# A change to a kernel

A Trainium2 kernel in Tile for eight cores. Each change is traced through the code before it is run; then its result is given, and at the end why.

## The inputs

From the reference program:

~~~python
D_MODEL = 2048
BATCH = 1
SEQ = 256
DEPTH = 2
N_MIXERS = 2
N_CONV_LAYERS = (DEPTH + 1) // 2
N_SB_LAYERS = DEPTH // 2
N_HEADS = 16
HEAD_DIM = D_MODEL // N_HEADS
CONV_WIDTH = 31
FFN_CONV_WIDTH = 3
D_FF = 5632
BLOCK_Q = 128
RMS_EPS = 1e-6
LN_EPS = 1e-5
kernel_name = "hybrid_conformer_stickbreaking_convffn_adaln"
_drawn_inputs = setup_float32
def setup_float32(seed: int = 0) -> dict:
    key = jax.random.key(0)
    ks = jax.random.split(key, 24)
    D, F = D_MODEL, D_FF
    nrm = jax.random.normal
    f32 = jnp.float32
    return {
        'x': nrm(ks[0], (BATCH, SEQ, D), f32),
        'c': nrm(ks[1], (BATCH, D), f32),
        'mix_norm_g': 1.0 + 0.01 * nrm(ks[2], (DEPTH, D), f32),
        'mix_mod_w': nrm(ks[3], (DEPTH, D, 3 * D), f32) * (0.5 * D ** -0.5),
        'mix_mod_b': 0.01 * nrm(ks[4], (DEPTH, 3 * D), f32),
        'cv_pw1_w': nrm(ks[5], (N_CONV_LAYERS, D, 2 * D), f32) * D ** -0.5,
        'cv_pw1_b': 0.01 * nrm(ks[6], (N_CONV_LAYERS, 2 * D), f32),
        'cv_dw_w': nrm(ks[7], (N_CONV_LAYERS, CONV_WIDTH, D), f32) * CONV_WIDTH ** -0.5,
        'cv_dw_b': 0.01 * nrm(ks[8], (N_CONV_LAYERS, D), f32),
        'cv_ln_g': 1.0 + 0.01 * nrm(ks[9], (N_CONV_LAYERS, D), f32),
        'cv_ln_b': 0.01 * nrm(ks[10], (N_CONV_LAYERS, D), f32),
        'cv_pw2_w': nrm(ks[11], (N_CONV_LAYERS, D, D), f32) * D ** -0.5,
        'cv_pw2_b': 0.01 * nrm(ks[12], (N_CONV_LAYERS, D), f32),
        'sb_qkv_w': nrm(ks[13], (N_SB_LAYERS, D, 3 * D), f32) * D ** -0.5,
        'sb_o_w': nrm(ks[14], (N_SB_LAYERS, D, D), f32) * D ** -0.5,
        'ffn_norm_g': 1.0 + 0.01 * nrm(ks[15], (DEPTH, D), f32),
        'ffn_mod_w': nrm(ks[16], (DEPTH, D, 3 * D), f32) * (0.5 * D ** -0.5),
        'ffn_mod_b': 0.01 * nrm(ks[17], (DEPTH, 3 * D), f32),
        'ffn_up_w': nrm(ks[18], (DEPTH, D, 2 * F), f32) * D ** -0.5,
        'ffn_dw_w': nrm(ks[19], (DEPTH, FFN_CONV_WIDTH, 2 * F), f32) * FFN_CONV_WIDTH ** -0.5,
        'ffn_dw_b': 0.01 * nrm(ks[20], (DEPTH, 2 * F), f32),
        'ffn_down_w': nrm(ks[21], (DEPTH, F, D), f32) * F ** -0.5,
        'final_norm_g': 1.0 + 0.01 * nrm(ks[22], (D,), f32),
    }
def setup_float32(seed=0):
    import zlib
    import numpy as np
    out = dict(_drawn_inputs(seed))
    spreads = {}
    factors = {'mix_norm_g': 8.0,
     'mix_mod_b': 5.209,
     'cv_pw1_b': 8.0,
     'cv_dw_b': 8.0,
     'cv_ln_g': 8.0,
     'cv_ln_b': 21.606,
     'cv_pw2_b': 8.0,
     'ffn_norm_g': 8.0,
     'ffn_mod_b': 5.09,
     'ffn_dw_b': 8.0,
     'final_norm_g': 32.481}
    for name, (base, spread) in spreads.items():
        noise = np.random.default_rng([zlib.crc32(name.encode()), seed]).standard_normal(out[name].shape)
        drawn = base * np.exp(spread * noise) if base else spread * noise
        out[name] = __import__('jax').numpy.asarray(drawn.astype(out[name].dtype))
    for name, factor in factors.items():
        out[name] = (out[name] * factor).astype(out[name].dtype)
    return out
def setup_inputs():
    return {k: jnp.asarray(v).astype(jnp.bfloat16) for k, v in setup_float32(0).items()}
~~~

## The kernel

This version passes the check below. Parts that the changes do not touch are left out, as marked.

~~~python
import math
import ml_dtypes
import numpy as np
from concourse import bass, mybir
BF = mybir.dt.bfloat16
F32 = mybir.dt.float32
AF = mybir.ActivationFunctionType
OP = mybir.AluOpType
AX = mybir.AxisListType
ALL = [list(range(8))]
D = 2048
RMS_EPS = 1e-6
# ... lines 13 to 42 left out
        tc.manual_schedule(engines={eng.PE, eng.DVE, eng.Activation, eng.Pool, eng.SP}),
    ):
        Kernel(tc, nc, ins, out, cp, wp, ap, tp, pp).run()
class Kernel:
    def __init__(self, tc, nc, ins, out, cp, wp, ap, tp, pp):
        self.tc, self.nc, self.ins, self.out = tc, nc, ins, out
        self.cp, self.wp, self.ap, self.tp, self.pp = cp, wp, ap, tp, pp
        self.wd, self.wbytes, self.wlast = [], 0, None
    def mm(self):
        return self.pp.tile([128, 512], F32, name="mm", tag="mm", bufs=4)
    def cv(self):
        return self.pp.tile([128, 512], F32, name="cv", tag="cv", bufs=2)
    def ms(self):
        return self.pp.tile([128, 512], F32, name="ms", tag="ms", bufs=2)
    def junk(self, n):
        p = self.cv()
        for _ in range(n):
            self.nc.tensor.matmul(p[:, 0:128], self.eyeb, self.eyeb, start=True, stop=True)
    def wdma(self, dst, src):
        ins = self.nc.sync.dma_start(out=dst, in_=src).ins
        size = 2
        for d in dst.shape:
            size *= d
        self.wbytes += size
        while len(self.wd) > 1 and self.wd[0][1] <= self.wbytes - WINDOW:
            self.wlast = self.wd.pop(0)[0]
        if self.wlast is not None:
            self.tc.add_manual_dep(
                ins,
                self.wlast.name,
                mybir.DependencyInfo(mybir.DependencyClass.Sync, mybir.DependencyReason.DATA),
# ... lines 74 to 86 stand in the diff
        self.setup()
        evs = []
        evs = [self.ap.tile([128, 8, ZW // 2], F32, name=f"evz{h}") for h in range(2)]
        self.evz = [evs, evs]
        self.evv = [self.ap.tile([128, 8, 256], BF, name=f"evv{h}") for h in range(2)]
# ... lines 92 to 103 left out
    def gather(self, dst, src, a2a=False, cols=None):
        dst = dst if cols is None else dst[:, :, 0:cols]
        s = self.cc.sems[self.nsem]
        self.nsem += 1
        if a2a:
            inc = self.cc.remote_dma_broadcast_einops(dst[:], src, remote_sem=s, rearrange="R p S f -> S p R f")
        else:
            inc = self.cc.remote_dma_broadcast_einops(dst[:], src, remote_sem=s, repeat="R p f -> S p R f")
        self.cc.wait_inc(s, inc, acquire=[dst[:]])
    def setup(self):
        nc, ins, cp = self.nc, self.ins, self.cp
# ... lines 115 to 117 left out
        self.pid = nc.sync.partition_id()
# ... lines 119 to 123 left out
        cstb = cp.tile([128, 3, 128], BF, name="cst_sb")
        a = nc.scalar
        a.dma_start(out=cstb[:], in_=cst[:].rearrange("p (a b) -> p a b", a=3))
        self.x_in = cp.tile([128, 2, 256], BF, name="x_in")
        a.dma_start(out=self.x_in[:], in_=ins["x"][0].rearrange("(h p) c -> p h c", p=128))
        G1 = cp.tile([10, 256], BF, name="G1")
        G2 = cp.tile([31, 256], BF, name="G2")
        G3 = cp.tile([13, 256], BF, name="G3")
        S3 = self.ap.tile([8, 2, 704], BF, name="S3", tag="rsend", bufs=2)
        g = nc.gpsimd
        mb = lambda n, p: ins[n].rearrange("l (j c) -> l j c", c=2048)[:, :, bass.ds(p * 256, 256)]
        a.dma_start(out=G2[:, :], in_=ins["cv_dw_w"][0])
        a.dma_start(out=G1[8:10, :], in_=ins["mix_norm_g"][:, :])
        g.dma_start(out=G1[0:6, :], in_=mb("mix_mod_b", gpid))
        g.dma_start(out=G1[6:8, :], in_=ins["cv_pw1_b"][0].rearrange("(j c) -> j c", c=2048)[:, bass.ds(gpid * 256, 256)])
        gv = lambda n: ins[n].rearrange("r (g c) -> r g c", g=2)[:, :, bass.ds(gpid * 704, 704)]
        g.dma_start(
            out=S3[0:6, :, :],
            in_=ins["ffn_dw_w"].rearrange("l k (g c) -> (l k) g c", g=2)[:, :, bass.ds(gpid * 704, 704)],
        )
# ... lines 144 to 159 stand in the diff
        nc.tensor.transpose(p[:, 0:16], S1[:], self.eyeb[0:16, 0:16])
        nc.scalar.activation(self.sc[:], p[:, 0:16], AF.Silu)
        f = cp.tile([128, 2, 128], F32, name="cst_f")
        nc.vector.tensor_copy(f[:], cstb[:, 0:2, :])
        self.eye, self.tri = f[:, 0, :], f[:, 1, :]
        self.oneb = cp.tile([128, 1], BF, name="oneb")
        nc.vector.memset(self.oneb[:], 1.0)
        self.ones = cp.tile([128, 128], F32, name="ones")
        nc.vector.memset(self.ones[:], 1.0)
        self.dn = [self.wp.tile([128, 6, 1024], BF, name=f"dn{q}") for q in range(2)]
        self.act = self.ap.tile([128, 6, 256], BF, name="act")
        for t in (*self.dn, self.act):
            nc.gpsimd.memset(t[64:128, 5, :], 0.0)
        self.xs = cp.tile([128, 2, 256], F32, name="xs")
        for h in range(2):
            p = self.pp.tile([128, 256], BF, name="trp", tag="ms", bufs=2)
            for t in range(2):
                nc.tensor.transpose(p[:, t * 128 : t * 128 + 128], self.x_in[:, h, t * 128 : t * 128 + 128], self.eyeb)
            nc.vector.tensor_copy(self.xs[:, :, h * 128 : h * 128 + 128], p[:].rearrange("p (t f) -> p t f", t=2))
        self.V1 = cp.tile([128, 2, 10], F32, name="V1")
        self.V2 = cp.tile([128, 2, 31], F32, name="V2")
# ... lines 181 to 187 stand in the diff
        self.wsum = cp.tile([128, 2, 11], F32, name="wsum")
    def rows(self, G, n, V, scale):
        p = self.pp.tile([128, 2, 64], BF, name="trp", tag="ms", bufs=2)
        for t in range(2):
            self.nc.tensor.transpose(p[:, t, 0:n], G[:, t * 128 : t * 128 + 128], self.eyeb[0:n, 0:n])
        self.nc.vector.tensor_scalar(out=V[:], in0=p[:, :, 0:n], scalar1=scale, scalar2=None, op0=OP.mult)
    def diag(self, out, col, e):
        if e == 0:
            self.nc.vector.tensor_scalar(out=out, in0=self.eyeb, scalar1=col, scalar2=None, op0=OP.mult)
        elif e == 1:
            self.nc.scalar.activation(out, self.eyeb, AF.Copy, scale=col)
        else:
            self.nc.gpsimd.tensor_scalar(out=out, in0=self.eyeb, scalar1=col, scalar2=None, op0=OP.mult)
    def make_dg31(self, lo, hi, engines):
        for n, i in enumerate(range(lo, hi)):
            self.diag(self.dg31[:, i, :], self.V2[:, i // 31, i % 31 : i % 31 + 1], engines[n % len(engines)])
    def load_v3(self):
        nc = self.nc
        S3 = self.S3
        comb = self.cp.tile([8, 2, 64], BF, name="comb")
        nc.vector.tensor_copy(comb[:], S3[:, :, 256:320])
        p = self.pp.tile([128, 11, 8], BF, name="trp", tag="ms", bufs=2)
        for m in range(11):
            pair, gv = divmod(m, 2)
            c = pair * 128 if pair < 2 else 320 + (pair - 2) * 128
            src = comb[:].rearrange("r g c -> r (g c)") if m == 10 else S3[:, gv, c : c + 128]
            nc.tensor.transpose(p[:, m, :], src, self.eyeb[0:8, 0:8])
        nc.vector.tensor_copy(self.V3[:], p[:])
        for l in range(2):
# ... lines 217 to 235 stand in the diff
        for j in parts:
            w = self.mod_w.pop((s, j))
            for t in range(2):
                c = j * 2 + t
                for k in range(16):
# ... lines 241 to 243 left out
        V, b0 = (self.V1, 3 * (s // 2)) if s % 2 == 0 else (self.V, 3 * (s // 2))
        lo, hi = min(parts), max(parts) + 1
        m = self.cp.tile([128, 6], F32, name=f"mod{s}_{lo}")
        nc.vector.tensor_tensor(
            out=m[:, lo * 2 : hi * 2].rearrange("p (j t) -> p j t", t=2),
            in0=p[:, lo * 2 : hi * 2].rearrange("p (j t) -> p j t", t=2),
            in1=V[:, :, b0 + lo : b0 + hi].rearrange("p t j -> p j t"),
            op=OP.add,
        )
        return m
    def mod_A(self, s, m):
        g = self.V1[:, :, 8 + s // 2] if s % 2 == 0 else self.V[:, :, 6 + s // 2]
        A = self.cp.tile([128, 2], F32, name=f"A{s}")
        self.nc.vector.scalar_tensor_tensor(
# ... lines 258 to 278 stand in the diff
        self.nc.vector.tensor_scalar(
            out=payf[:, 130:131], in0=p[:, 0:1], scalar1=1.0 / D, scalar2=RMS_EPS / 8, op0=OP.mult, op1=OP.add
        )
    def rsqrt(self, x, side=None):
        v = self.nc.vector
        y = self.tp.tile([128, 3], F32, name="rsy")
        t = self.tp.tile([128, 3], F32, name="rst")
        xh = self.tp.tile([128, 1], F32, name="rsx")
# ... lines 287 to 290 left out
        v.tensor_scalar(out=xh[:], in0=x[:], scalar1=0.5, scalar2=None, op0=OP.mult)
        v.tensor_scalar(
            out=y[:, 0:1].bitcast(I32), in0=t[:, 0:1].bitcast(I32), scalar1=-1, scalar2=0x5F3759DF, op0=OP.mult, op1=OP.add
        )
        for i in range(2):
            yi, ti = y[:, i : i + 1], t[:, i + 1 : i + 2]
            v.scalar_tensor_tensor(out=ti, in0=yi, scalar=xh[:], in1=yi, op0=OP.mult, op1=OP.mult)
            if i == 0 and side:
                side()
            v.scalar_tensor_tensor(out=y[:, i + 1 : i + 2], in0=ti, scalar=1.5, in1=yi, op0=OP.subtract, op1=OP.mult)
        return y[:, 2:3]
    def rstd_a(self, s, h):
        ss = self.tp.tile([128, 1], F32, name="ss")
        self.nc.vector.tensor_reduce(out=ss[:], in_=self.evz[s % 2][h][:, :, 130], axis=AX.X, op=OP.add)
        return self.rsqrt(ss)
    def rstd_b(self, y):
        nc = self.nc
        p = self.ms()
        nc.tensor.matmul(p[:, 0:128], y.to_broadcast([128, 128]), self.eye, start=True, stop=True)
        r = self.ap.tile([128, 128], F32, name="rbc", tag="rbc", bufs=3)
        nc.scalar.copy(r[:], p[:, 0:128])
        return r
    def proj(self, s, h, lhs):
        p = self.mm()
        n = 129 if h == 0 else 128
        ev = self.evz[s % 2][h][:].bitcast(BF)
        for k in range(16):
            r, t = divmod(k, 2)
# ... lines 319 to 333 stand in the diff
        self.ffn(1)
    def load_pw1(self):
        w = self.ins["cv_pw1_w"][0]
        self.pw1 = [self.load_cols(w, self.pid * 256 + 2048 * j) for j in range(2)]
    def conformer(self):
        nc = self.nc
        self.load_up(0)
        self.load_down(0)
        self.load_mod(1, (2,))
        self.load_mod(2, (1, 0, 2))
        w = self.ins["sb_qkv_w"][0]
        self.qkv = [self.load_cols(w, self.pid * 256 + 2048 * j) for j in range(3)]
        self.ow = self.load_cols(self.ins["sb_o_w"][0])
        self.load_mod(3, (1, 0))
        gp = self.ap.tile([128, 2, 286], BF, name="gp")
# ... lines 349 to 401 stand in the diff
        if h == 0:
            nc.vector.tensor_tensor(out=bv, in0=pv[:, 128:129], in1=self.V1[:, t, 6:7], op=OP.add)
            nc.vector.tensor_scalar(
                out=bg, in0=pg[:, 128:129], scalar1=self.V1[:, t, 7:8], scalar2=0.5, op0=OP.add, op1=OP.mult
            )
        vt = self.tp.tile([128, 128], F32, name="vt")
        gt = self.tp.tile([128, 128], F32, name="gt")
        nc.vector.tensor_tensor(out=gt[:], in0=pg[:, 0:128], in1=r[:], op=OP.mult)
        nc.scalar.activation(gt[:], gt[:], AF.Tanh, bias=bg, scale=0.5)
        nc.vector.tensor_tensor(out=vt[:], in0=pv[:, 0:128], in1=r[:], op=OP.mult)
        nc.scalar.activation(vt[:], vt[:], AF.Identity, bias=bv)
        nc.vector.scalar_tensor_tensor(
            out=gp[:, t, 30 + h * 128 : 158 + h * 128], in0=gt[:], scalar=1.0, in1=vt[:], op0=OP.add, op1=OP.mult
        )
    def conv_tile(self, h, t, gp):
        nc = self.nc
        p = self.cv()
        for k in range(31):
            nc.tensor.matmul(
                p[:, 0:128],
                self.dg31[:, t * 31 + k, :],
                gp[:, t, h * 128 + k : h * 128 + k + 128],
# ... lines 424 to 435 stand in the diff
        for i in range(2):
            for t in range(2):
                nc.tensor.matmul(p[:, i : i + 1], self.vb[:, i, t, :], self.oneb[:], start=t == 0, stop=t == 1)
        st = self.tp.tile([128, 3], F32, name="lnst")
# ... lines 440 to 446 stand in the diff
        nc.vector.tensor_reduce(out=st[:, 0:3], in_=self.evs[h][:].rearrange("p r c -> p c r"), axis=AX.X, op=OP.add)
        p = self.ms()
        bc = lambda i: p[:, i * 128 : i * 128 + 128].unsqueeze(1).to_broadcast([128, 2, 128])
        nc.tensor.matmul(p[:, 0:128], st[:, 0:1].to_broadcast([128, 128]), self.eye, start=True, stop=True)
        nc.vector.scalar_tensor_tensor(
            out=st[:, 3:4], in0=st[:, 0:1], scalar=st[:, 2:3], in1=st[:, 1:2], op0=OP.mult, op1=OP.add
# ... lines 453 to 458 stand in the diff
            nc.vector.tensor_tensor(out=v[:, t, :], in0=v[:, t, :], in1=p[:, 128:256], op=OP.mult)
            nc.scalar.activation(
                pay[:, t, :], v[:, t, :], AF.Silu, scale=self.V[:, t, 10:11], bias=self.V[:, t, 11:12]
            )
        self.gather(self.evv[h], pay[:].rearrange("p t f -> p (t f)"))
    def colproj(self, w, h, mg):
        nc = self.nc
        for t in range(2):
            p = self.mm()
            for k in range(16):
                r, tt = divmod(k, 2)
                nc.tensor.matmul(
                    p[:, 0:128],
                    w[:, k, t * 128 : t * 128 + 128],
                    self.evv[h][:, r, tt * 128 : tt * 128 + 128],
                    start=k == 0,
                    stop=k == 15,
                )
            x = self.xs[:, t, h * 128 : h * 128 + 128]
            nc.vector.scalar_tensor_tensor(
                out=x, in0=p[:, 0:128], scalar=mg[:, 4 + t : 5 + t], in1=x, op0=OP.mult, op1=OP.add
            )
    def load_up(self, l):
        w = self.ins["ffn_up_w"][l]
        self.up = [self.wp.tile([128, 16, n], BF, name=f"up{q}", tag=f"up{q}") for q, n in enumerate((768, 640))]
        for q, parts in enumerate((((0, 320), (5888, 448)), ((320, 384), (5632, 256)))):
            o = 0
            for c0, n in parts:
                self.load_k(self.up[q][:, :, o : o + n], w[:, bass.ds(self.pid * 704 + c0, n)], 4 if n < 320 else 2)
                o += n
    def load_down(self, l):
# ... lines 490 to 511 stand in the diff
        def evac(m, h, p):
            if h == 0:
                nc.scalar.activation(u[:, m, 0:2], p[:, 128:129].to_broadcast([128, 2]), AF.Copy, scale=-1.0)
                nc.scalar.activation(
                    C[:, m : m + 1],
                    p[:, 128:129],
                    AF.Identity,
                    scale=self.wsum[:, l, m : m + 1],
# ... lines 520 to 556 stand in the diff
                def job(m=m):
                    q, c = where[m]
                    p = self.proj(s, h, lambda k: up[q][:, k, c : c + 128])
# ... lines 560 to 582 stand in the diff
                if not send:
                    send.append(self.ap.tile([128, 8, 256], BF, name="rsend", tag="rsend", bufs=2))
                p = self.mm()
                for i, k in enumerate((0, 1, 5, 2, 3, 4)):
                    nc.tensor.matmul(
                        p[:, 0:128],
                        dn[M // 8][:, k, (M % 8) * 128 : (M % 8) * 128 + 128],
# ... lines 590 to 596 left out
                else:
                    nc.scalar.copy(o, p[:, 0:128])
# ... lines 599 to 601 left out
        st = {}
        def gate():
            st["g"] = self.mod(s, (2,))
        def resid(h):
            p = self.ms()
            for r in range(8):
                nc.tensor.matmul(p[:, 0:256], self.eyeb, self.evr[h][:, r, :], start=r == 0, stop=r == 7)
            for t in range(2):
                x = self.xs[:, t, h * 128 : h * 128 + 128]
                nc.vector.scalar_tensor_tensor(
                    out=x,
                    in0=p[:, t * 128 : t * 128 + 128],
                    scalar=st["g"][:, 4 + t : 5 + t],
                    in1=x,
# ... lines 616 to 626 stand in the diff
                self.A2 = self.mod_A(2, self.m2)
            def gate2():
                self.mg2 = self.mod(2, (2,))
# ... lines 630 to 666 stand in the diff
        def tile(h, m):
            w = self.qkv[m // 2]
            return self.proj(2, h, lambda k: w[:, k, (m % 2) * 128 : (m % 2) * 128 + 128])
        def evac(h, m, p):
            if h == 0:
                nc.scalar.copy(bias[:, m : m + 1], p[:, 128:129])
            tmp = self.tp.tile([128, 128], F32, name="qt")
            nc.vector.tensor_tensor(out=tmp[:], in0=p[:, 0:128], in1=st["r", h][:], op=OP.mult)
            nc.scalar.activation(T[:, m, h * 128 : h * 128 + 128], tmp[:], AF.Identity, bias=bias[:, m : m + 1])
        def vtr(h):
            p = self.pp.tile([128, 256], BF, name="trp", tag="ms", bufs=2)
            for hd in range(2):
                nc.tensor.transpose(p[:, hd * 128 : hd * 128 + 128], T[:, 4 + hd, h * 128 : h * 128 + 128], self.eyeb)
# ... lines 680 to 716 left out
        def stick(h):
            nb = h + 1
            z, sp = st["ze", h]
            sps = self.mm()
            a = self.tp.tile([128, 512], BF, name="a", bufs=2)
            for b in reversed(range(nb)):
                d = slice(b * 256, b * 256 + 256)
                nc.tensor.matmul(sps[:, d], self.tri, sp[:, d], start=True, stop=b == nb - 1)
                if b < nb - 1:
                    nc.tensor.matmul(sps[:, d], self.ones[:], sp[:, 256:512], start=False, stop=True)
                nc.vector.tensor_tensor(out=z[:, d], in0=z[:, d], in1=sps[:, d], op=OP.subtract)
                nc.scalar.activation(a[:, d], z[:, d], AF.Exp)
            st["a", h] = a
        def mix(h):
            nb = h + 1
            a = st["a", h]
            op = self.cv()
            for hd in range(2):
                for b in range(nb):
                    c = (b * 2 + hd) * 128
                    nc.tensor.matmul(
                        op[:, hd * 128 : hd * 128 + 128], vtok[:, b, hd, :], a[:, c : c + 128], start=b == 0, stop=b == nb - 1
                    )
            pay = self.ap.tile([128, 256], BF, name="payv", tag="payv", bufs=2)
            nc.vector.tensor_copy(pay[:], op[:, 0:256])
            self.gather(self.evv[h], pay[:])
        y = self.rstd_a(2, 0)
        ps = [tile(0, 0), tile(0, 1)]
        st["r", 0] = self.rstd_b(y)
        for m in range(2):
# ... lines 747 to 780 stand in the diff
        sq = self.tp.tile([128, 2, 128], BF, name="sq")
        xg = self.tp.tile([128, 2, 128], BF, name="xg")
        p = self.ms()
        pt = self.pp.tile([128, 256], BF, name="trp2", tag="cv", bufs=2)
        pay = self.ap.tile([128, 256], BF, name="payv", tag="payv", bufs=2)
        for t in range(2):
            nc.scalar.activation(sq[:, t, :], xs[:, t, :], AF.Square)
            nc.tensor.matmul(p[:, 0:1], sq[:, t, :], self.oneb[:], start=t == 0, stop=t == 1)
            nc.vector.tensor_scalar(
                out=xg[:, t, :], in0=xs[:, t, :], scalar1=self.V[:, t, 8:9], scalar2=None, op0=OP.mult
            )
        st = self.tp.tile([128, 1], F32, name="fss")
        nc.vector.tensor_scalar(
            out=st[:], in0=p[:, 0:1], scalar1=1.0 / D, scalar2=RMS_EPS / 8, op0=OP.mult, op1=OP.add
        )
        self.gather(self.evf[h], st[:])
        for t in range(2):
            nc.tensor.transpose(pt[:, t * 128 : t * 128 + 128], xg[:, t, :], self.eyeb)
        nc.scalar.copy(pay[:], pt[:])
        self.gather(self.evz[0][h], pay[:].bitcast(F32), cols=128)
    def final(self, h):
        nc = self.nc
        ss = self.tp.tile([128, 1], F32, name="ss")
        nc.vector.tensor_reduce(out=ss[:], in_=self.evf[h][:, :, 0], axis=AX.X, op=OP.add)
        ss = self.rsqrt(ss)
        ev = self.evz[0][h][:, :, 0:128].bitcast(BF)
        o = self.ap.tile([128, 8, 256], BF, name=f"o{h}", tag="rsend", bufs=2)
        for i in range(4):
            d = slice(i * 2, i * 2 + 2)
            if i % 2:
                nc.scalar.activation(o[:, d, :], ev[:, d, :], AF.Copy, scale=ss)
            else:
                nc.vector.tensor_scalar(out=o[:, d, :], in0=ev[:, d, :], scalar1=ss, scalar2=None, op0=OP.mult)
        for i in range(2):
            nc.sync.dma_start(
                out=self.out[0, h * 128 : h * 128 + 128, i * 1024 : i * 1024 + 1024],
                in_=o[:, i * 4 : i * 4 + 4, :].rearrange("p r c -> p (r c)"),
            )
~~~

## The check

Each version is built for the chip and then run in the instruction-level simulator with its race detector on. The run must end, and the outputs must be finite and agree with the reference within bounds. A version can fail by a data race, a semaphore race, a deadlock, NaN or inf, wrong values, a read of memory that it has not written, or a refusal by the build. The simulator fills memory that was never written with NaN and refuses most reads of bytes that still belong to an earlier tile. Tile gives a tile its slot at its first write; tiles of one tag take their slots in the order in which the code first writes them, while other ready work may be reordered; a deadlock over slots is found when the kernel is built.

## Change 1, to the kernel above

~~~diff
--- before.py
+++ after.py
@@ -74,13 +74,15 @@
                 reason="pace",
             )
         self.wd.append((ins, self.wbytes))
-    def load_k(self, t, w, step=4):
+    def load_k(self, t, w, step=4, between=None):
         w = w.rearrange("(k p) c -> p k c", p=128)
         for k in range(0, 16, step):
             self.wdma(t[:, k : k + step, :], w[:, k : k + step, :])
-    def load_cols(self, w, col=None):
-        t = self.wp.tile([128, 16, 256], BF, name="w8", tag="w8", bufs=6)
-        self.load_k(t, w if col is None else w[:, bass.ds(col, 256)])
+            if between:
+                between()
+    def load_cols(self, w, col=None, between=None):
+        t = self.wp.tile([128, 16, 256], BF, name="w8", tag="w8", bufs=7)
+        self.load_k(t, w if col is None else w[:, bass.ds(col, 256)], between=between)
         return t
     def run(self):
         nc, ins = self.nc, self.ins
@@ -144,16 +146,20 @@
         g.dma_start(out=S3[6:8, :, :], in_=gv("ffn_dw_b"))
         self.mod_w = {}
         self.load_mod(0, (1, 0))
-        self.load_pw1()
+        w = ins["cv_pw1_w"][0]
+        self.pw1 = [self.load_cols(w, self.pid * 256)]
         q = nc.sync
-        q.dma_start(out=G3[0:6, :], in_=mb("ffn_mod_b", self.pid))
-        q.dma_start(out=G3[6:8, :], in_=ins["ffn_norm_g"][:, :])
-        q.dma_start(out=G3[8:9, :], in_=ins["final_norm_g"][:].rearrange("(a c) -> a c", a=1))
-        for i, n in enumerate(("cv_dw_b", "cv_ln_g", "cv_ln_b", "cv_pw2_b")):
-            q.dma_start(out=G3[9 + i : 10 + i, :], in_=ins[n][:, :])
-        self.load_mod(0, (2,))
+        small = [(G3[0:6, :], mb("ffn_mod_b", self.pid)), (G3[6:8, :], ins["ffn_norm_g"][:, :])]
+        small += [(G3[8:9, :], ins["final_norm_g"][:].rearrange("(a c) -> a c", a=1))]
+        small += [(G3[9 + i : 10 + i, :], ins[n][:, :]) for i, n in enumerate(("cv_dw_b", "cv_ln_g", "cv_ln_b", "cv_pw2_b"))]
+        def one():
+            if small:
+                dst, src = small.pop(0)
+                q.dma_start(out=dst, in_=src)
+        self.pw1.append(self.load_cols(w, self.pid * 256 + 2048, between=one))
+        self.load_mod(0, (2,), between=one)
+        self.load_mod(1, (1, 0))
         self.pw2 = self.load_cols(ins["cv_pw2_w"][0])
-        self.load_mod(1, (1, 0))
         self.eyeb, self.neg = cstb[:, 0, :], cstb[:, 2, :]
         self.sc = cp.tile([128, 16], BF, name="sc")
         p = self.pp.tile([128, 128], BF, name="trp", tag="ms", bufs=2)
@@ -181,7 +187,7 @@
         self.V = cp.tile([128, 2, 13], F32, name="V")
         self.V3 = cp.tile([128, 11, 8], F32, name="V3")
         self.rows(G2, 31, self.V2, 0.5)
-        self.dg31 = cp.tile([128, 62, 128], BF, name="dg31", tag="dgA")
+        self.dg31 = cp.tile([128, 62, 128], BF, name="dg31", tag="big")
         self.make_dg31(0, 33, (0, 0, 1))
         self.rows(G1, 10, self.V1, 1.0)
         self.S3, self.G3 = S3, G3
@@ -217,19 +223,10 @@
             nc.vector.tensor_reduce(
                 out=self.wsum[:, l, :], in_=self.V3[:, :, l * 3 : l * 3 + 3], axis=AX.X, op=OP.add
             )
-    def new_dg3(self, l):
-        return self.cp.tile([128, 33, 128], BF, name=f"dg3_{l}", tag="dgA" if l else "dgB")
-    def dg3_jobs(self, l, dg, ms, engines):
-        return [
-            lambda n=n, m=m, k=k: self.diag(
-                dg[:, m * 3 + k, :], self.V3[:, m, l * 3 + k : l * 3 + k + 1], engines[n % len(engines)]
-            )
-            for n, (m, k) in enumerate((m, k) for m in ms for k in range(3))
-        ]
-    def load_mod(self, s, parts):
+    def load_mod(self, s, parts, between=None):
         w = self.ins["mix_mod_w" if s % 2 == 0 else "ffn_mod_w"][s // 2]
         for j in parts:
-            self.mod_w[s, j] = self.load_cols(w, self.pid * 256 + 2048 * j)
+            self.mod_w[s, j] = self.load_cols(w, self.pid * 256 + 2048 * j, between)
     def mod(self, s, parts):
         nc = self.nc
         p = self.ms()
@@ -258,21 +255,27 @@
             out=A[:], in0=m[:, 2:4], scalar=1.0, in1=g, op0=OP.add, op1=OP.mult
         )
         return A
-    def send_z(self, s, h, m, A):
+    def z_ss(self, h, p=None):
+        xs = self.xs[:, :, h * 128 : h * 128 + 128]
+        sq = self.tp.tile([128, 2, 128], BF, name="sq")
+        p = self.ms() if p is None else p
+        for t in range(2):
+            self.nc.scalar.activation(sq[:, t, :], xs[:, t, :], AF.Square)
+            self.nc.tensor.matmul(p[:, 0:1], sq[:, t, :], self.oneb[:], start=t == 0, stop=t == 1)
+        return p
+    def send_z(self, s, h, m, A, p=None):
         nc = self.nc
         payf = self.ap.tile([128, ZW // 2], F32, name="pay", tag="pay", bufs=2)
         pay = payf[:].bitcast(BF)
         xs = self.xs[:, :, h * 128 : h * 128 + 128]
         pv = pay[:, 0:260].rearrange("p (t f) -> p t f", t=2)
-        sq = self.tp.tile([128, 2, 128], BF, name="sq")
-        nc.scalar.copy(pv[:, :, 128:130], m[:, 0:2].unsqueeze(2).to_broadcast([128, 2, 2]))
-        p = self.ms()
-        for t in range(2):
-            nc.scalar.activation(sq[:, t, :], xs[:, t, :], AF.Square)
-            nc.tensor.matmul(p[:, 0:1], sq[:, t, :], self.oneb[:], start=t == 0, stop=t == 1)
+        if p is None:
+            p = self.z_ss(h)
+        for t in range(2):
             nc.vector.tensor_scalar(
                 out=pv[:, t, 0:128], in0=xs[:, t, :], scalar1=A[:, t : t + 1], scalar2=None, op0=OP.mult
             )
+        nc.scalar.copy(pv[:, :, 128:130], m[:, 0:2].unsqueeze(2).to_broadcast([128, 2, 2]))
         self.put_ss(payf, p)
         self.gather(self.evz[s % 2][h], payf[:])
     def put_ss(self, payf, p):
@@ -319,15 +322,13 @@
             self.nc.tensor.matmul(p[:, 0:n], lhs(k), ev[:, r, t * 130 : t * 130 + n], start=k == 0, stop=k == 15)
         return p
     def body(self):
+        pss = [self.z_ss(h, self.cv()) for h in range(2)]
         m0 = self.mod(0, (1, 0))
         A0 = self.mod_A(0, m0)
         for h in range(2):
-            self.send_z(0, h, m0, A0)
-        self.junk(24)
+            self.send_z(0, h, m0, A0, pss[h])
+        self.junk(30)
         self.make_dg31(33, 62, (0, 0, 1))
-        self.load_v3()
-        self.rows(self.G3, 13, self.V, 1.0)
-        self.dg = [self.new_dg3(0), None]
         self.conformer()
         self.ffn(0)
         self.attention()
@@ -349,53 +350,52 @@
         nc.vector.memset(gp[:, :, 0:30], 0.0)
         self.bias1 = self.cp.tile([128, 4], F32, name="bias_pw1")
         self.hb1 = self.cp.tile([128, 2], F32, name="hb_pw1")
-        self.cvb = self.ap.tile([128, 2, 2, 128], F32, name="cvb", tag="u")
-        dg0 = self.dg3_jobs(0, self.dg[0], (0, 2, 10, 5, 7, 9, 4, 6, 8, 1, 3), (0, 0, 1))
-        def some(n):
-            for _ in range(n):
-                dg0.pop(0)()
+        self.cvb = self.ap.tile([128, 2, 2, 128], F32, name="cvb", tag="cvq")
         tile = lambda h, j, t: self.proj(0, h, lambda k: self.pw1[j][:, k, t * 128 : t * 128 + 128])
         ps = {}
         y0 = self.rstd_a(0, 0)
-        for j, t in ((0, 0), (0, 1)):
-            ps[0, j, t] = tile(0, j, t)
+        ps[0, 0, 0] = tile(0, 0, 0)
+        ps[0, 0, 1] = tile(0, 0, 1)
         r0 = self.rstd_b(y0)
         y1 = self.rstd_a(0, 1)
         for t in range(2):
             ps[0, 1, t] = tile(0, 1, t)
             self.glu(0, t, ps[0, 0, t], ps[0, 1, t], r0, gp)
-        for t in range(2):
-            ps[1, 0, t] = tile(1, 0, t)
+        self.load_v3()
+        self.rows(self.G3, 13, self.V, 1.0)
+        ps[1, 0, 0] = tile(1, 0, 0)
         r1 = self.rstd_b(y1)
-        st = {}
         for t in range(2):
             self.conv_tile(0, t, gp)
+        ps[1, 0, 1] = tile(1, 0, 1)
+        self.conv_stats(0)
+        for t in range(2):
             ps[1, 1, t] = tile(1, 1, t)
             self.glu(1, t, ps[1, 0, t], ps[1, 1, t], r1, gp)
-        self.conv_stats(0)
         mg = self.mod(0, (2,))
-        some(6)
-        self.conv_tile(1, 0, gp)
-        self.ln_send(0)
-        self.conv_tile(1, 1, gp)
-        self.conv_stats(1)
-        some(6)
+        ln0 = self.ln_a(0)
         m1 = self.mod(1, (1, 0))
         A1 = self.mod_A(1, m1)
         gb = self.tp.tile([128, 2], F32, name="gb")
         nc.vector.tensor_tensor(out=gb[:], in0=mg[:, 4:6], in1=self.V[:, :, 12], op=OP.mult)
+        self.ln_b(0, *ln0)
+        self.conv_tile(1, 0, gp)
         for t in range(2):
             nc.vector.tensor_scalar(
                 out=self.xs[:, t, :], in0=self.xs[:, t, :], scalar1=gb[:, t : t + 1], scalar2=None, op0=OP.add
             )
         self.colproj(self.pw2, 0, mg)
         self.send_z(1, 0, m1, A1)
-        self.ln_send(1)
-        some(len(dg0))
+        self.conv_tile(1, 1, gp)
+        self.conv_stats(1)
+        def ln():
+            self.ln1 = self.ln_a(1)
+        def ln2():
+            self.ln_b(1, *self.ln1)
         def second():
             self.colproj(self.pw2, 1, mg)
             self.send_z(1, 1, m1, A1)
-        self.second = second
+        self.second = [(4, ln), (6, ln2), (9, second)]
     def glu(self, h, t, pv, pg, r, gp):
         nc = self.nc
         bv, bg = self.bias1[:, t : t + 1], self.hb1[:, t : t + 1]
@@ -424,12 +424,12 @@
                 start=k == 0,
                 stop=k == 30,
             )
-        b = self.V[:, t, 9:10]
         if t == 0:
             self.vb = self.tp.tile([128, 2, 2, 128], BF, name="cvsb", bufs=2)
-        nc.scalar.activation(self.vb[:, 1, t, :], p[:, 0:128], AF.Square, bias=b)
-        nc.vector.tensor_scalar(out=self.cvb[:, h, t, :], in0=p[:, 0:128], scalar1=b, scalar2=None, op0=OP.add)
-        nc.scalar.activation(self.vb[:, 0, t, :], p[:, 0:128], AF.Identity, bias=b)
+        v = self.cvb[:, h, t, :]
+        nc.vector.tensor_scalar(out=v, in0=p[:, 0:128], scalar1=self.V[:, t, 9:10], scalar2=None, op0=OP.add)
+        nc.scalar.activation(self.vb[:, 1, t, :], v, AF.Square)
+        nc.vector.tensor_copy(self.vb[:, 0, t, :], v)
     def conv_stats(self, h):
         nc = self.nc
         p = self.ms()
@@ -440,7 +440,7 @@
         nc.vector.tensor_scalar(out=st[:, 0:2], in0=p[:, 0:2], scalar1=1.0 / D, scalar2=None, op0=OP.mult)
         nc.vector.tensor_scalar(out=st[:, 2:3], in0=p[:, 0:1], scalar1=-1.0 / D, scalar2=None, op0=OP.mult)
         self.gather(self.evs[h], st[:])
-    def ln_send(self, h):
+    def ln_a(self, h):
         nc = self.nc
         v = self.cvb[:, h]
         st = self.tp.tile([128, 5], F32, name="lnr")
@@ -453,6 +453,10 @@
         )
         nc.vector.tensor_scalar(out=st[:, 4:5], in0=st[:, 3:4], scalar1=0.0, scalar2=LN_EPS, op0=OP.max, op1=OP.add)
         rs = self.rsqrt(st[:, 4:5], lambda: nc.vector.tensor_tensor(out=v, in0=v, in1=bc(0), op=OP.subtract))
+        return p, rs
+    def ln_b(self, h, p, rs):
+        nc = self.nc
+        v = self.cvb[:, h]
         nc.tensor.matmul(p[:, 128:256], rs.to_broadcast([128, 128]), self.eye, start=True, stop=True)
         pay = self.ap.tile([128, 2, 128], BF, name="payv", tag="payv", bufs=2)
         for t in range(2):
@@ -490,22 +494,21 @@
         w = self.ins["ffn_down_w"][l]
         for q in range(2):
             t = self.dn[q]
-            cs = slice(q * 1024, q * 1024 + 1024)
-            for i, r0 in enumerate((0, 128, 320, 448, 576)):
-                self.wdma(t[:, i, :], w[r0 : r0 + 128, cs])
-            self.wdma(t[0:64, 5, :], w[256:320, cs])
+            for c in range(0, 1024, 256):
+                cs = slice(q * 1024 + c, q * 1024 + c + 256)
+                ts = slice(c, c + 256)
+                self.wdma(t[:, 0:2, ts], w[0:256, cs].rearrange("(k p) c -> p k c", p=128))
+                self.wdma(t[:, 2:5, ts], w[320:704, cs].rearrange("(k p) c -> p k c", p=128))
+                self.wdma(t[0:64, 5, ts], w[256:320, cs])
     def ffn(self, l):
         nc = self.nc
         s = 2 * l + 1
-        dg, up, dn, act = self.dg[l], self.up, self.dn, self.act
+        up, dn, act = self.up, self.dn, self.act
         if l == 0:
             self.load_up(1)
             self.load_mod(3, (2,))
-            self.dg[1] = self.new_dg3(1)
-            dg1 = self.dg3_jobs(1, self.dg[1], range(11), (0, 0, 1))
-        u = self.ap.tile([128, 11, 258], BF, name="u", tag="u")
+        u = self.cp.tile([128, 11, 258], F32, name="u", tag="big")
         C = self.ap.tile([128, 11], F32, name="C", tag="C")
-        held = {}
         rb = {}
         where = {0: (0, 0), 2: (0, 128), 10: (0, 256), 5: (0, 384), 7: (0, 512), 9: (0, 640)}
         where |= {4: (1, 0), 6: (1, 128), 8: (1, 256), 1: (1, 384), 3: (1, 512)}
@@ -520,37 +523,33 @@
                     bias=self.V3[:, m, 6 + l : 7 + l],
                 )
             nc.vector.tensor_tensor(out=u[:, m, 2 + h * 128 : 130 + h * 128], in0=p[:, 0:128], in1=rb[h][:], op=OP.mult)
-        def conv(m, h):
-            p = self.cv()
-            for k in range(3):
-                nc.tensor.matmul(
-                    p[:, 0:128], dg[:, m * 3 + k, :], u[:, m, h * 128 + k : h * 128 + k + 128], start=k == 0, stop=k == 2
-                )
+        ys = {}
+        def conv_a(m, h):
+            y = self.tp.tile([128, 128], F32, name="cy", bufs=10)
+            ys[m, h] = y
+            tap = lambda k: (u[:, m, h * 128 + k : h * 128 + k + 128], self.V3[:, m, l * 3 + k : l * 3 + k + 1])
+            nc.scalar.activation(y[:], tap(0)[0], AF.Identity, scale=tap(0)[1], bias=C[:, m : m + 1])
+            return y, tap
+        def conv_b(m, h, y, tap):
+            for k in (1, 2):
+                nc.vector.scalar_tensor_tensor(out=y[:], in0=tap(k)[0], scalar=tap(k)[1], in1=y[:], op0=OP.mult, op1=OP.add)
+            if m == 10:
+                sg = self.tp.tile([128, 128], F32, name="sgc", bufs=2)
+                nc.scalar.activation(sg[64:128, :], y[0:64, :], AF.Silu)
+                ys["s", h] = sg
+            elif m % 2 == 0:
+                nc.scalar.activation(y[:], y[:], AF.Silu)
+        def conv_c(m, h):
             hs = slice(h * 128, h * 128 + 128)
-            c = C[:, m : m + 1]
             if m == 10:
-                sg = self.tp.tile([64, 128], F32, name="sgc")
-                nc.scalar.activation(sg[:], p[0:64, 0:128], AF.Silu, bias=c[0:64])
-                nc.vector.scalar_tensor_tensor(
-                    out=act[0:64, 5, hs], in0=p[64:128, 0:128], scalar=c[64:128], in1=sg[:], op0=OP.add, op1=OP.mult
-                )
-            elif m in (0, 2):
-                sg = self.tp.tile([128, 128], F32, name="hold", bufs=10)
-                nc.scalar.activation(sg[:], p[:, 0:128], AF.Silu, bias=c)
-                held[m, h] = sg
-            elif m in (5, 7, 9):
-                v = self.tp.tile([128, 128], F32, name="hold", bufs=10)
-                nc.scalar.activation(v[:], p[:, 0:128], AF.Identity, bias=c)
-                held[m, h] = v
-            elif m in (1, 3):
-                nc.vector.scalar_tensor_tensor(
-                    out=act[:, m // 2, hs], in0=p[:, 0:128], scalar=c, in1=held[m - 1, h][:], op0=OP.add, op1=OP.mult
-                )
-            else:
-                sg = self.tp.tile([128, 128], F32, name="sg")
-                nc.scalar.activation(sg[:], p[:, 0:128], AF.Silu, bias=c)
-                nc.vector.tensor_tensor(out=act[:, m // 2, hs], in0=sg[:], in1=held[m + 1, h][:], op=OP.mult)
-        wait, pend = [], []
+                y, sg = ys.pop((m, h)), ys.pop(("s", h))
+                nc.vector.tensor_tensor(out=act[0:64, 5, hs], in0=y[64:128, :], in1=sg[64:128, :], op=OP.mult)
+            elif (m ^ 1, h) in done:
+                a, b = ys.pop((m, h)), ys.pop((m ^ 1, h))
+                nc.vector.tensor_tensor(out=act[:, m // 2, hs], in0=a[:], in1=b[:], op=OP.mult)
+            done.add((m, h))
+        done = set()
+        wait, pa, pb, pc = [], [], [], []
         def ups(h, ms):
             out = []
             for m in ms:
@@ -560,23 +559,29 @@
                     wait.append((m, h, p))
                     if h in rb:
                         ev()
-                    if len(pend) > 2:
-                        conv(*pend.pop(0))
                 out.append(job)
             return out
         def ev():
             while wait:
                 m, h, p = wait.pop(0)
                 evac(m, h, p)
-                pend.append((m, h))
+                step()
+                pa.append((m, h, *conv_a(m, h)))
+        def step():
+            while pc:
+                conv_c(*pc.pop(0))
+            while pa:
+                j = pa.pop(0)
+                conv_b(*j)
+                pc.append(j[:2])
+        def flush():
+            step()
+            step()
         def ra(h):
             st["y", h] = self.rstd_a(s, h)
         def rbj(h):
             rb[h] = self.rstd_b(st["y", h])
             ev()
-        def flush():
-            while pend:
-                conv(*pend.pop(0))
         def down(h):
             send = []
             def job(M):
@@ -616,11 +621,14 @@
                     op0=OP.mult,
                     op1=OP.add,
                 )
-        A, B = (0, 2, 10, 5, 7, 9), (4, 6, 8, 1, 3)
+        A, B = (5, 7, 9, 0, 2, 10), (1, 3, 4, 6, 8)
         a0 = ups(0, A)
-        jobs = [lambda: ra(0)] + a0[:2] + [lambda: rbj(0)] + a0[2:3] + [self.second] + a0[3:]
-        b0 = ups(0, B)
-        jobs += b0[:2] + [lambda: ra(1)] + b0[2:] + [lambda: rbj(1), gate] + ups(1, A)
+        jobs = [a0[0], a0[1], lambda: rbj(0)] + a0[2:] + ups(0, B)
+        jobs.insert(0, lambda: ra(0))
+        for i, f in reversed(self.second):
+            jobs.insert(i, f)
+        jobs.insert(-2, lambda: ra(1))
+        jobs += [lambda: rbj(1)] + ups(1, A) + ups(1, B) + [flush, gate]
         if l == 0:
             def mods2():
                 self.m2 = self.mod(2, (1, 0))
@@ -630,37 +638,35 @@
             def mods3():
                 self.m3 = self.mod(3, (1, 0))
                 self.A3 = self.mod_A(3, self.m3)
-            def send1():
+            def res1():
                 resid(1)
+            def z1():
                 self.send_z(2, 1, self.m2, self.A2)
-            jobs += [mods2] + down(0)
-            tail = ups(1, B) + [flush, gate2] + down(1)
-            tail.insert(4, lambda: resid(0))
-            tail.insert(6, lambda: self.send_z(2, 0, self.m2, self.A2))
-            n = len(jobs)
-            jobs += tail
-            for i, j in enumerate(jobs):
-                j()
-                if i > 4 and dg1:
-                    dg1.pop(0)()
-            self.load_down(1)
-            self.second = send1
-            self.mods3 = mods3
-        else:
-            jobs += down(0)
-            tail = ups(1, B) + [flush] + down(1)
-            tail.insert(4, lambda: resid(0))
-            tail.insert(5, lambda: self.send_final(0))
-            tail.insert(11, lambda: self.final(0))
-            jobs += tail
+            d1 = down(1)
+            jobs += down(0) + [mods2] + d1[:6] + [lambda: resid(0)] + d1[6:10]
+            jobs += [lambda: self.send_z(2, 0, self.m2, self.A2)] + d1[10:]
             for j in jobs:
                 j()
+            self.load_down(1)
+            self.second = [res1, z1]
+            self.mods3, self.gate2 = mods3, gate2
+        else:
+            d = [down(0), down(1)]
+            for c in range(8):
+                for h in range(2):
+                    jobs += d[h][2 * c : 2 * c + 2]
+            for j in jobs:
+                j()
+            self.junk(24)
+            resid(0)
+            self.send_final(0)
             resid(1)
             self.send_final(1)
+            self.final(0)
             self.final(1)
     def attention(self):
         nc = self.nc
-        T = self.ap.tile([128, 6, 256], BF, name="qkvT", tag="u")
+        T = self.ap.tile([128, 6, 256], BF, name="qkvT", tag="cvq")
         vtok = self.ap.tile([128, 2, 2, 128], BF, name="vtok")
         bias = self.cp.tile([128, 6], F32, name="bias_qkv")
         st = {}
@@ -747,34 +753,35 @@
             evac(0, m, ps[m])
         for m in range(2, 6):
             evac(0, m, tile(0, m))
-            if m == 4:
-                self.second()
+            if m in (3, 4):
+                self.second[m - 3]()
         nc.scalar.preload_act_table_set("natural_log_exp_and_others")
         vtr(0)
         score(0)
-        self.mods3()
+        self.gate2()
         y = self.rstd_a(2, 1)
-        ps = [tile(1, 0), tile(1, 1)]
+        ps = [tile(1, 0)]
         st["r", 1] = self.rstd_b(y)
-        for m in range(2):
-            evac(1, m, ps[m])
         stick(0)
+        evac(1, 0, ps[0])
+        evac(1, 1, tile(1, 1))
+        mix(0)
         evac(1, 2, tile(1, 2))
         evac(1, 3, tile(1, 3))
-        mix(0)
+        self.mods3()
+        self.colproj(self.ow, 0, self.mg2)
+        self.send_z(3, 0, self.m3, self.A3)
         evac(1, 4, tile(1, 4))
         evac(1, 5, tile(1, 5))
         score(1)
         vtr(1)
-        self.colproj(self.ow, 0, self.mg2)
-        stick(1)
-        self.send_z(3, 0, self.m3, self.A3)
-        mix(1)
-        nc.scalar.preload_act_table_set("silu_and_others")
+        def end():
+            mix(1)
+            nc.scalar.preload_act_table_set("silu_and_others")
         def second():
             self.colproj(self.ow, 1, self.mg2)
             self.send_z(3, 1, self.m3, self.A3)
-        self.second = second
+        self.second = [(4, lambda: stick(1)), (6, end), (9, second)]
     def send_final(self, h):
         nc = self.nc
         xs = self.xs[:, :, h * 128 : h * 128 + 128]
~~~

### Trace

1. Hunks in order.
- `load_k`/`load_cols`: a `between` hook; tag `w8` goes from 6 to 7 slots.
- `setup`: pw1 is loaded inline, seven G3 copies run between weight chunks, and `pw2` follows `load_mod(1, (1, 0))`.
- `dg31` takes tag `big`; the dg3 builders go; `load_mod` forwards `between`.
- `z_ss` is split from `send_z`; `body` runs it early in two `cv` banks; V3/V loading moves into `conformer`.
- `conformer`: new order, `cvb` on tag `cvq`, `second` becomes a list; `conv_tile` evacuates through DVE; `ln_send` splits into `ln_a`/`ln_b`.
- `load_down`: 256-column pieces.
- `ffn`: the 3-tap conv moves from PE to ACT and DVE; `u` becomes F32 in `cp` tag `big`; new tile order and job list; `down(0)`/`down(1)` interleave when l=1.
- `attention`: reordered; `T` on `cvq`; `stick(1)` and `mix(1)` are deferred into `ffn(1)`.

2. Space. `w8` grows by 16·256·2 = 8192 B. `dgB` (33·128·2 = 8448 B) disappears. `u` at 11·258·4 = 11352 B fits under `dg31`'s 15872 B. Tag `u` (5676 B) gives way to `cvq` (`T`, 3072 B). `cy` matches `hold` (10·512 B), and `sg` vanishes. Apart from default slot counts that are not printed, the total falls.

3. Are all G3 rows written? `small` holds 2+1+4 = 7 copies. `one` runs after each of the four chunks of pw1[1] and of mod(0,2), eight calls, the eighth finding an empty list. Rows 0:6, 6:8, 8, 9..12 make 13, and `self.rows(self.G3, 13, self.V, 1.0)` reads 13. V's first readers, `conv_tile(0, ...)`, come after it in the new order. V3 and wsum are read first in `ffn(0)`. Each name has its writer first.

4. Does the SP queue deadlock on `w8`? First writes: m01, m00, pw1a, pw1b, m02, m11, m10, pw2, m12, m21, m20, m22, q0, q1, q2, ow, m31, m30, m32.
- The 8th needs one release, given by `mod(0, (1, 0))`, whose weights are tiles 1 and 2.
- q2 (15th) needs eight; pw2 goes at job `second` in `ffn(0)`.
- ow (16th) needs m12, freed by `gate`.
- m31 and m30 need m21 and m20, freed by `mods2`.
- m32 (19th) needs m22, freed by `gate2`, now in attention.
`load_down(1)` queues behind m32, but `gate2` uses only the 12th tile and nothing before it reads the new `dn`. `mods3`, after `gate2`, reads tiles 17 and 18, which precede m32. No cycle.

5. Tag `big`. `u`'s first write is `evac(5, 0)` under `rbj(0)`. The last reader of `dg31` is `conv_tile(1, 1)`, issued in `conformer` before any `ffn` job, so the slot comes free without PE waiting on itself. The second `u` follows the first one's last taps.

6. PSUM slots.
- `pss` holds both `cv` slots; `mod(0)` uses `ms`; `put_ss` reads each before `junk` needs one.
- `ln_a(0)` keeps one `ms` while `mod(1, (1, 0))` uses the other, then `ln_b` writes columns 128:256 of the first. Its `start` clears bits over that bank, and column group 0:128 has already finished, so no open sum is lost.
- In `ffn(0)`, `ln` sits right after `rbj(0)` and `ln2` two tiles later; neither tile nor its evacuation takes `ms`.
- `mm`: ps[0,0,0], ps[0,0,1], ps[0,1,0], ps[0,1,1] fill four; `glu(0, ...)` frees them. Later at most four are live. Two wait before `rbj(0)` in `ffn(1)`, then `stick(1)` takes one. The counts hold.

7. Job positions. After `ra(0)` is inserted: 0 ra, 1–2 tiles 5 and 7, 3 rbj, 4 tile 9, 5 tile 0, 6 tile 2, 7 tile 10, 8–12 B. Inserting at 9, 6, 4 in that order keeps indices valid. `insert(-2, ra(1))` lands after `second`, so evz[1] has been sent before DVE waits on it.

8. Does the conv pipeline hold more than 10 `cy` tiles? Before the write for m=1, tiles 5,7,9,0,2,10 are live: seven with it. At m=3 tile 10 is popped, at m=4 the pair 0/1 goes, then 2/3. The peak is seven. The last trips drain through `flush`, two `step` calls: the first does c of the older and b of the newest, the second c of the newest. All of `act` is written before `down(0)`.

9. Conv arithmetic. y = tap0·u + C, then taps 1 and 2: the former three diagonal matmuls plus bias. `u[:, m, 0:2]` is set at h=0; for h=1, columns 128..257 include 128 and 129 from h=0. Even m takes Silu in `conv_b`, before `conv_c` multiplies whichever partner finishes second. This matches the old even-gate, odd-value pairing.

10. Tile 10. ACT writes `sg[64:128]` from `y[0:64]`; DVE multiplies `y[64:128]` by `sg[64:128]`. Both SBUF inputs start in one quadrant, so the Trainium skill's hang with two SBUF inputs in different quadrants (the Vector engine page) does not arise. The DVE output at partition 0 from inputs at 64 was also in the removed form. For the ACT shift, the skill states no prohibition; starts 0 and 64 with 64 partitions lie on quadrant boundaries. Only the written half of `sg` is read.

11. Can a peer's remote write hit a buffer still being read? `send_z(1,0)` needs evv[0] from all cores, which follows their stats and so their h=0 `proj`. `send_z(2,0)` needs evr[0] from all, after every h=0 up tile. `send_z(3,0)` needs every `mix(0)`, which depends on tiles m=0..5. The deferred `mix(1)` writes evv[1], last read by `resid(1)`, whose result each core sent in `send_z(2,1)`. `send_final(h)` needs evr[h] from all. Each reuse is ordered by data.

12. `rsend`, two slots: S3 ends at `load_v3`; `ffn(1)` keeps two sends live together, and o0, o1 come after both gathers. The gather lines inside `down` are left out; only the interleaving of its sixteen jobs changes. `load_down` writes k = 0,1 from rows 0:256, k = 2..4 from 320:704 and half of k = 5 from 256:320, over all four column pieces: the same map as before.

13. Deferred `stick(1)`: `z` is in0 beside a PSUM in1; its allocation is left out, and no later `score` competes. The tiles evacuated before `end` are 5, 7, 9 and 0; `conv_b` has reached only odd ones, so no Silu falls between `stick(1)`'s Exp and the table preload.

14. Weighing: no fault was found. The riskiest access is the new `u` in `dg31`'s slot, closed by `self.conv_tile(1, 1, gp)` preceding every evacuation; next is m32's wait, closed by `self.gate2()`, which uses only the 12th tile and comes before anything that reads m32 or the new `dn`. The left-out lines leave some doubt. The forecast is a pass.

Verdict before the run: it passes the check (chance of passing: 79 in 100).

### Result

The version passed the check.

## Why change 1 passed

A near version deadlocked:

~~~text
concourse.bass_interp.DeadlockException: Deadlock detected!
Tile ms_279 (needed by I-280, InstMatmult from kernel.py::238) is waiting for a slot of tag 'ms' (without tag= or offset=, a tile's tag is its name) of pool 'ps' (bufs=2); all of that tag's slots are held by ms_268, ms_274.
Tile w8_174 (needed by I-175, InstDMACopy from kernel.py::62) is waiting for a slot of tag 'w8' (without tag= or offset=, a tile's tag is its name) of pool 'wts' (bufs=7); all of that tag's slots are held by w8_132, w8_137, w8_142, w8_147, w8_156, w8_164, w8_169.
If the tiles on a line above must be live at the same time, raise bufs= for their tag or give some of them another tag.
[cut]
~~~

From that version to this one:

~~~diff
--- before.py
+++ after.py
@@ -256,8 +256,8 @@
         )
         return A
-    def z_ss(self, h):
+    def z_ss(self, h, p=None):
         xs = self.xs[:, :, h * 128 : h * 128 + 128]
         sq = self.tp.tile([128, 2, 128], BF, name="sq")
-        p = self.ms()
+        p = self.ms() if p is None else p
         for t in range(2):
             self.nc.scalar.activation(sq[:, t, :], xs[:, t, :], AF.Square)
@@ -323,5 +323,5 @@
         return p
     def body(self):
-        pss = [self.z_ss(h) for h in range(2)]
+        pss = [self.z_ss(h, self.cv()) for h in range(2)]
         m0 = self.mod(0, (1, 0))
         A0 = self.mod_A(0, m0)
~~~

The sharpest place was the early sum of squares in `body`. `pss = [self.z_ss(h, self.cv()) for h in range(2)]` keeps two PSUM tiles alive until `put_ss(payf, p)` reads them inside `send_z`. Between the two stands `m0 = self.mod(0, (1, 0))`, which begins with `p = self.ms()`.

Tag `ms` has two slots (`bufs=2`), and so has `cv`. In the near version `z_ss` took `p = self.ms()`, so both `ms` slots were held. The message agrees: `ms_279`, needed by a matmul, waits while `ms_268` and `ms_274` hold the tag. These are likely the two `z_ss` sums and the tile of `mod(0, (1, 0))`. Each sum's last reader is `put_ss(payf, p)`; it does not read `A0` itself, but in the code's order it stands on DVE behind the scaling by `A0` in `send_z`, and `A0` needs that very `mod`: a cycle.

The second line, `w8_174` waiting on seven held `w8` tiles, is likely a consequence: `mod` never reads its weights, so none is freed.

The passing version gives the sums the two `cv` slots, and nothing asks for `cv` until `self.junk(30)`, after both sends. The rule, that a tile gets its slot at its first write, is stated under the check, and the message fits it. The build stopped there, so no program reached a chip.

The trace in hindsight. The forecast was right. Step 6 decided it: "`pss` holds both `cv` slots; `mod(0)` uses `ms`" is the exact separation that the near version lacked. The closing step nevertheless named `u` in `dg31`'s slot as riskiest, not this one.

Step 13's "only odd ones" holds: the tiles before `end` are 5, 7, 9 and 0, and evacuating 0 runs `step()` first, so `conv_b` has reached 5, 7 and 9. The allocation of `z` is left out, so that part of step 13 cannot be read from the printed lines. One clause of step 3 is wrong: `V3` is not read first in `ffn(0)`, since `load_v3` itself reads it to form `wsum`. It does so after writing it, so the step's conclusion stands. 

Steps 12 and 13 rested partly on left-out lines. The pass settles the doubts over `w8` and `big` slots for the build and simulator.

To carry over. When a PSUM tile is computed earlier and kept across another routine, count that routine's tiles of the same tag against its `bufs`, and check whether the held tile's last reader depends on that routine.
